# A change to a kernel

A Trainium2 kernel in raw Bass. Each change is traced through the code before it is run; then its result is given, and at the end why.

## The inputs

From the reference program:

~~~python
D_MODEL = 2048
BATCH = 1
SEQ = 256
DEPTH = 2
CHUNK = 64
N_MIXERS = 2
Q_BLOCK = 128
MLA_HEADS = 16
QK_NOPE = 128
QK_ROPE = 64
V_HEAD = 128
Q_LORA = 512
KV_LORA = 512
ROPE_THETA = 10000.0
MLA_QK = QK_NOPE + QK_ROPE
MLA_WIDTH = MLA_HEADS * V_HEAD
MLA_IN = Q_LORA + KV_LORA + QK_ROPE + MLA_WIDTH
ML_HEADS = 8
ML_QK = 128
ML_V = 256
ML_QK_WIDTH = ML_HEADS * ML_QK
ML_WIDTH = ML_HEADS * ML_V
CONV_W = 4
ML_IN = 2 * ML_QK_WIDTH + 2 * ML_WIDTH + 2 * ML_HEADS + ML_WIDTH
ALPHA = (2 * DEPTH) ** 0.25
BETA = (8 * DEPTH) ** -0.25
EPS = 1e-6
DEPTH_2 = 1
HEAD_DIM = 128
N_HEADS_A = D_MODEL // 256
N_KV_A = max(1, N_HEADS_A // 4)
N_HEADS_B = D_MODEL // 256
GRID_W = 64
NA_ROWS = 8
NA_COLS = 16
ROPE_AXIS_DIM = HEAD_DIM // 2
D_FF = -(-(8 * D_MODEL) // (3 * 256)) * 256
NORM_EPS = 1e-6
D_IN = sum(IN_SPLITS)
_drawn_inputs = setup_inputs
def setup_inputs(seed=0):
    out = dict(first_inputs(seed))
    for name, value in second_inputs(seed + 1).items():
        if name != "x":
            out[name + "_2"] = value
    return out
def setup_inputs(seed=0):
    import zlib
    import numpy as np
    out = dict(_drawn_inputs(seed))
    spreads = {}
    factors = {'mla_q_norm': 8.0,
     'mla_kv_norm': 8.0,
     'ml_conv_b': 8.0,
     'ml_head_norm': 8.0,
     'b_ada_2': 3.21,
     'norm1_w_2': 8.0,
     'q_norm_w_2': 8.0,
     'k_norm_w_2': 8.0,
     'nat_rpb_2': 8.0,
     'norm2_w_2': 3.644}
    for name, (base, spread) in spreads.items():
        noise = np.random.default_rng([zlib.crc32(name.encode()), seed]).standard_normal(out[name].shape)
        drawn = base * np.exp(spread * noise) if base else spread * noise
        out[name] = __import__('jax').numpy.asarray(drawn.astype(out[name].dtype))
    for name, factor in factors.items():
        out[name] = (out[name] * factor).astype(out[name].dtype)
    return out
~~~

## The kernel

This version passes the check below. Parts that the changes do not touch are left out, as marked.

~~~python
from contextlib import ExitStack
import concourse.bass as bass
from concourse import mybir
import numpy as np
ALU = mybir.AluOpType
ACT = mybir.ActivationFunctionType
AX_X = mybir.AxisListType.X
F32 = mybir.dt.float32
F32R = mybir.dt.float32r
I32 = mybir.dt.int32
P = 128
SEQ = 256
TOK = SEQ // P
D = 2048
KD = D // P
COLS = 1024
HALF = 512
RING = 4
EPS = 1e-6
NEG = -3.0e38
MLA_H, NOPE, ROPE, LORA = 16, 128, 64, 512
MLA_SCALE = float(NOPE + ROPE) ** -0.5
ALPHA = 4.0 ** 0.25
ML_H, ML_QK, ML_V = 8, 128, 256
ML_SCALE = float(ML_QK) ** -0.5
TAPS = 4
N_A, N_KV, HD = 8, 2, 128
GRID_W, NA_COLS, REL_R, REL_C = 64, 16, 6, 31
# ... lines 29 to 33 left out
for _name, _n in (("q_norm", 4), ("kv_norm", 4), ("ln_w0", 16), ("ln_b0", 16), ("head_norm", 16), ("conv_w", 64),
                  ("conv_b", 16), ("norm1", 16), ("norm2", 16), ("c", 16)):
# ... lines 36 to 38 left out
for _name, _n in (("ident", 128), ("inv_freq", 32), ("causal", 256), ("window", 64), ("toeplitz", 191),
                  ("cos", 128), ("sin", 128), ("select", 1024)):
    CONST[_name] = (sum(n for _, n in CONST.values()), _n)
N_CONST = sum(n for _, n in CONST.values())
B_C = 0
B_Z = B_C + 16
# ... lines 45 to 48 left out
B_MO = B_V + 8
B_CONV = B_MO + 32
B_VOZ = B_CONV + 32
B_LO = B_VOZ + 96
B_QA = B_LO + 32
B_KVA = B_QA + 16
B_QB = B_KVA + 8
B_KB = B_QB + 16
B_VB = B_KB + 16
B_MERGE = B_VB + 16
B_WO = B_MERGE + 96
B_FFN = B_WO + 32
# ... lines 61 to 82 stand in the diff
              "mlk": B_VOZ, "lo0": B_LO + 16, "lo1": B_QA, "qa": B_KVA, "kva": B_QB, "qb": B_KB, "kb": B_VB,
              "vb": B_MERGE, "wo0": B_WO + 16, "wo1": B_FFN, "down0": B_DOWN + KF, "down1": B_DOWN + 2 * KF}
for _n, _name in enumerate(("mv0", "mv1", "mo_0", "mo_1", "mz0", "mz1")):
    LAST_BLOCK[_name] = B_VOZ + 16 * (_n + 1)
for _q in range(2):
    for _name, _end in (("ga", 16), ("oa", 24), ("gb", 40), ("ob", 48)):
        LAST_BLOCK[f"{_name}{_q}"] = B_MERGE + 48 * _q + _end
# ... lines 90 to 97 stand in the diff
            "mo_0": 8, "mo_1": 9, "mz0": 10, "mz1": 11,
            "qa": 12, "kva": 13, "qb": 14, "kb": 15, "vb": 16, "ga0": 17, "gb0": 18, "ga1": 19,
            "gb1": 20, "wo0": 21, "wo1": 22, "ffn0": 23}
N_UNITS = len(ADA_UNIT)
def two_block_kernel(nc, positions, x, xT, pack, const, gate_b, qk_norm, rpbT, mla_w_in, mla_w_qb, mla_w_kvb,
# ... lines 103 to 106 left out
    with ExitStack() as ctx:
        def at(name, kb, shape, dt=F32):
            return nc.alloc_sbuf_tensor_at(name, shape, dt, offset=BASE + int(kb * K))
# ... lines 110 to 114 left out
        XH = at("XH", 48, [P, KD, SEQ], F32R)
        XL = at("XL", 64, [P, KD, SEQ], F32R)
# ... lines 117 to 122 left out
        small_raw = at("small_raw", 128, [P, KD, ROPE])
        small_hi = at("small_hi", 132, [P, KD, ROPE], F32R)
        small_lo = at("small_lo", 136, [P, KD, ROPE], F32R)
# ... lines 126 to 135 left out
        qrT = at("qrT", 184, [P, MLA_H // 2, SEQ])
        rope_tmp = at("rope_tmp", 128, [P, 2, HALF])
# ... lines 138 to 147 left out
        oz = at("oz", 176.5, [P, TOK, D])
# ... lines 149 to 155 stand in the diff
        qaT = at("qaT", 144, [P, N_A, SEQ])
# ... lines 157 to 164 left out
        kaT = at("kaT", 180, [P, N_KV, SEQ])
        na_bias = at("na_bias", 182, [P, GRID_W, N_A, REL_R])
# ... lines 167 to 175 left out
        tmp = at("tmp", 200, [P, COLS])
        ident = at("ident", 204, [P, P])
# ... lines 178 to 188 left out
        nmax2 = at("nmax2", 206.96875, [P, 32])
# ... lines 190 to 207 stand in the diff
        gF = at("gF", 132, [8, SEQ])
        gM = at("gM", 133, [8, SEQ])
        causal = at("causal", 134, [P, SEQ])
        G_col = at("G_col", 135, [P, TOK, ML_H])
# ... lines 212 to 224 stand in the diff
        block_done = sem("block_done")
        turn_done = sem("turn_done")
        tile_split = sem("tile_split")
        taps_done = sem("taps_done")
        product_done = sem("product_done")
        freed_sem = {"act": sem("act_freed"), "dve": sem("dve_freed"), "split": tile_split, "taps": taps_done,
# ... lines 231 to 237 left out
        def ev(name):
            if name not in events:
                events[name] = sem("e_" + name)
            return events[name]
        def att_sems(tag):
            return {n: sem(f"{tag}_{n}") for n in ("scored", "maxed", "exped", "turned", "copied", "summed", "scaled",
# ... lines 244 to 249 left out
            return pk[:, o:o + 1]
# ... lines 251 to 257 stand in the diff
        def landed(n, j):
# ... lines 259 to 261 left out
        def acc_part(u):
            vec, part = u // 4, (u % 4) * HALF
# ... lines 264 to 266 left out
        flat = "p a b -> p (a b)"
# ... lines 268 to 345 left out
        def _(pool):
            def load(name, dst, src):
                pool.dma_start(dst, src).then_inc(ev(name), 16)
            def cst(name, p0=0, p1=P):
                o, n = CONST[name]
                return const[p0:p1, o:o + n]
# ... lines 352 to 382 left out
            pool.wait_ge(*complete("qrT"))
            load("rows0", *bcast(row_w[:, :], ln_w[0:1, :]))
# ... lines 385 to 395 stand in the diff
            pool.wait_ge(M2["lo"], 16)
            load("rows1", *bcast(row_w[:, :], ln_w[1:2, :]))
            load("rows1", *bcast(row_b[:, :], ln_b[1:2, :]))
            load("tables2", cos2[:, :, :].rearrange(flat), cst("cos"))
# ... lines 400 to 411 stand in the diff
            init_acc(3, acc_g[:, :], 5 * D, D, 4)
            ada_units(12, N_UNITS)
            pool.wait_ge(*complete("ffn10"))
            load("final_row", *bcast(final_row[:, :], final_w))
        @block.scalar
        def _(act):
            own = [0]
            def link(ins):
                own[0] += 1
                ins.then_inc(s_act, 1)
                act.wait_ge(s_act, own[0])
# ... lines 423 to 430 left out
            def rest(n0, nb):
                c0 = landed(n0, 0)
                with act.Fori(1, nb // RING) as g:
                    for j in range(RING):
                        hi_block(RING * g + (n0 + j), j, 16 * g + c0)
            def turn(name):
                act.wait_ge(*complete(name))
                return grp(name)
            def each_tok(name, dst, func=None, scale=1.0, width=COLS, src=lambda ap: ap):
                turn(name)
                for tok in range(TOK):
                    if func is not None:
                        ins = nc.scalar.activation(dst(tok), src(T(name, tok, width)), func)
                    elif scale != 1.0:
                        ins = nc.scalar.mul(dst(tok), src(T(name, tok, width)), scale)
                    else:
                        ins = nc.scalar.copy(dst(tok), src(T(name, tok, width)))
                ins.then_inc(freed_sem["act"], 1)
            def whole(name, dst, scale=1.0, width=4 * HALF):
                g = turn(name)
                src = ps[:, g:g + width]
                (nc.scalar.mul(dst, src, scale) if scale != 1.0 else nc.scalar.copy(dst, src)) \
                    .then_inc(freed_sem["act"], 1)
            def operand_full(names, event, gain, shift):
                for n, name in enumerate(names):
# ... lines 456 to 466 stand in the diff
                        u = i - 2
# ... lines 468 to 472 left out
                        nc.scalar.copy(prT[:, u % 2, 0:nk], ps[:, b:b + nk]).then_inc(S["copied"], 1)
# ... lines 474 to 493 left out
            nc.scalar.copy(small_hi[:, :, :], small_raw[:, :, :]).then_inc(ev("small_hi"), 1)
            first4(B_Z)
            act.wait_ge(ev("angles"), 1)
            nc.scalar.activation(sin_t[:, :, :], rot[:, :, :], ACT.Sin).then_inc(ev("sincos"), 1)
            nc.scalar.activation(cos_t[:, :, :], ang[:, :, :], ACT.Sin).then_inc(ev("sincos"), 1)
            g = turn("c")
            for i in range(4):
                if i >= 2:
# ... lines 502 to 510 stand in the diff
            each_tok("z1", lambda t: z_tok[:, t, COLS:], ACT.Silu)
# ... lines 512 to 536 left out
            for q, name in enumerate(("mlq", "mlk")):
                first4((B_CONV + 16, B_VOZ)[q])
                g = turn(name)
                for k in range(8):
                    f = 8 * q + k
                    nc.scalar.activation(conv_tmp[:, k, :], ps[:, g + k * SEQ:g + (k + 1) * SEQ], ACT.Identity,
                                         scale=col("conv_w", 3 * 16 + f), bias=col("conv_b", f)) \
                      .then_inc(ev("last_tap"), 1)
                for k in range(8):
                    act.wait_ge(taps_done, 8 * q + k + 1)
# ... lines 547 to 555 stand in the diff
                each_tok(name, lambda t: mv[:, t, 4 * q:4 * q + 4, 0:ML_V],
                         src=lambda ap: ap.rearrange("p (h e) -> p h e", e=ML_V))
# ... lines 558 to 560 left out
            nc.scalar.activation(ge[:, :], ge[:, :], ACT.Ln, bias=1.0).then_inc(ev("log1p"), 1)
            rest(B_VOZ + 16, 16)
            act.wait_ge(ev("stabiliser"), 1)
            nc.scalar.activation(gF[:, :], gF[:, :], ACT.Exp, scale=-1.0).then_inc(ev("exp_m"), 1)
# ... lines 565 to 598 left out
            rest(B_LO, 16)
# ... lines 600 to 605 stand in the diff
                  .then_inc(ev("x_squares"), 1)
            whole("g1", g_row[:, :])
            act.wait_ge(freed_sem["dve"], FREED["ada1"][1])
# ... lines 609 to 669 left out
            def ffn_out(p, parity):
# ... lines 671 to 677 stand in the diff
                nc.scalar.copy(dst, tmp[:, :].rearrange("p (k t) -> p k t", k=4)).then_inc(ev("ffn_hi"), 1)
# ... lines 679 to 700 left out
        def _(dve):
            own = [0]
            def mark(ins):
                own[0] += 1
                ins.then_inc(s_dve, 1)
                return own[0]
            def after(n):
                dve.wait_ge(s_dve, n)
            def link(ins):
                after(mark(ins))
# ... lines 711 to 727 left out
            def rest(n0, nb, name=None, hooks=()):
                if name not in ADA_UNIT and not hooks:
                    with dve.Fori(1, nb // RING) as g:
                        for j in range(RING):
                            lo_block(RING * g + (n0 + j), j)
                    return
                k = 0
                for b in range(nb - RING):
                    lo_block(n0 + RING + b, b % RING)
                    while name in ADA_UNIT and k * (nb - RING) < 16 * (b + 1):
                        ada_block(ADA_UNIT[name], k)
                        k += 1
                    if b < len(hooks):
                        hooks[b]()
            def turn(name):
                dve.wait_ge(*complete(name))
                return grp(name)
            def free(ins):
                ins.then_inc(freed_sem["dve"], 1)
# ... lines 747 to 755 left out
            def rotate(out1, out2, x1, x2, c, s, t1, t2):
                mark(nc.vector.tensor_tensor(t1, x1, c, ALU.mult))
                link(nc.vector.tensor_tensor(t2, x2, s, ALU.mult))
                link(nc.vector.tensor_tensor(out1, t1, t2, ALU.subtract))
                mark(nc.vector.tensor_tensor(t1, x1, s, ALU.mult))
                link(nc.vector.tensor_tensor(t2, x2, c, ALU.mult))
                return nc.vector.tensor_tensor(out2, t1, t2, ALU.add)
# ... lines 763 to 771 left out
            def standardise(freed):
                after(own[0])
                dve.wait_ge(freed_sem["dve"], freed)
# ... lines 775 to 781 left out
                for tok in range(TOK):
# ... lines 783 to 794 stand in the diff
                    if i < units:
# ... lines 796 to 862 left out
            dve.wait_ge(ev("small_hi"), 1)
            nc.vector.tensor_tensor(small_lo[:, :, :], small_raw[:, :, :], small_hi[:, :, :].bitcast(F32),
                                    ALU.subtract).then_inc(ev("small_lo"), 1)
# ... lines 866 to 869 left out
            for i in range(4):
# ... lines 871 to 887 stand in the diff
                nc.vector.scalar_tensor_tensor(out=CL[:, k, :], in0=ps[:, g + k * SEQ:g + (k + 1) * SEQ],
                                               scalar=col("q_norm", k) if k < 4 else col("kv_norm", k - 4),
                                               in1=CH[:, k, :].bitcast(F32), op0=ALU.mult, op1=ALU.subtract) \
                  .then_inc(tile_split, 1)
# ... lines 892 to 926 left out
                def do():
                    tok = i // 2
                    if i == 0:
                        dve.wait_ge(ev("rows0"), 32)
                        dve.wait_ge(*complete("x1Tb"))
                    if i % 2:
                        dve.wait_ge(ev("x1_rows"), i)
                    nc.vector.tensor_tensor(X[:, tok, :], X[:, tok, :], (row_b if i % 2 else row_w)[:, :],
                                            ALU.add if i % 2 else ALU.mult).then_inc(ev("x1_rows"), 1)
# ... lines 936 to 939 left out
            for q, name in enumerate(("mlq", "mlk")):
# ... lines 941 to 943 left out
                for s in range(1, TAPS):
                    for k in range(8):
# ... lines 946 to 954 left out
                        ins.then_inc(taps_done, 1) if s == TAPS - 1 else mark(ins)
# ... lines 956 to 973 stand in the diff
            dve.wait_ge(ev("log1p"), 1)
# ... lines 975 to 980 left out
            nc.vector.tensor_tensor(gF[:, :], gF[:, :], gM[:, :], ALU.add).then_inc(ev("stabiliser"), 1)
# ... lines 982 to 1057 left out
            first4(B_LO + 16)
            residual("lo0", 0)
# ... lines 1060 to 1065 stand in the diff
            for tok in range(TOK):
                link(nc.vector.tensor_tensor(X[:, tok, :], X[:, tok, :], row_w[:, :], ALU.mult))
                nc.vector.tensor_tensor(X[:, tok, :], X[:, tok, :], row_b[:, :], ALU.add).then_inc(ev("x2_rows"), 1)
# ... lines 1069 to 1096 left out
                def gain():
                    link(nc.vector.tensor_tensor(x, x, qkn[:, which, :].unsqueeze(1).broadcast_to([P, heads, HD]),
                                                 ALU.mult))
# ... lines 1100 to 1121 left out
            def wait_tables():
                dve.wait_ge(ev("tables2"), 64)
                dve.wait_ge(freed_sem["act"], FREED["qa"][1])
            def wait_kva():
                dve.wait_ge(freed_sem["act"], FREED["kva"][1])
            steps = []
# ... lines 1128 to 1132 left out
            rest(B_QB, 16, "qb", [wait_tables] + steps[0:10])
            first4(B_KB)
# ... lines 1135 to 1158 stand in the diff
                    i0 = 2 - 2 * blk
# ... lines 1160 to 1230 left out
            def ffn_blocks(p, g0, g1):
# ... lines 1232 to 1236 left out
                else:
# ... lines 1238 to 1244 stand in the diff
                dve.wait_ge(ev("ffn_hi"), p + 1)
                sl = (slice(None), slice(4 * p, 4 * p + 4) if isinstance(p, int) else bass.ds(4 * p, 4), slice(None))
                nc.vector.tensor_tensor(FL[sl], tmp[:, :].rearrange("p (k t) -> p k t", k=4), FH[sl].bitcast(F32),
                                        ALU.subtract).then_inc(ev("ffn_lo"), 1)
# ... lines 1249 to 1273 left out
        @block.tensor
# ... lines 1275 to 1283 stand in the diff
                ins.then_inc(turn_done, 1)
            def token_major(name, n0, nb, H, L, need=None, width=COLS, per_block=1, close=True):
                g = start(name)
                for b in range(nb):
                    j = b % RING
                    pe.wait_ge(lo_ready, n0 + b + 1)
                    for sub in range(per_block):
                        k = b * per_block + sub
                        if need is not None:
                            pe.wait_ge(*need(k))
                        for tok in range(TOK):
                            xh, xl = (m[:, k, tok * P:(tok + 1) * P] for m in (H, L))
                            for x, w, first in ((xh, hi, k == 0), (xh, lo, False), (xl, hi, False)):
                                for c in range(COLS // per_block // HALF):
                                    o = g + (2 * tok + c) * HALF
                                    c0 = (sub + c) * HALF
                                    ins = mm(ps[:, o:o + HALF], x, w[:, j, c0:c0 + HALF], start=first,
                                             stop=(k == nb * per_block - 1 and x is xl), skip_group_check=True)
                    ins.then_inc(block_done, 1)
            def feature_block(g, k, j, H, L, first, last):
                for m in range(8):
                    for w, x, lead in ((hi, H, True), (hi, L, False), (lo, H, False)):
                        o = g + m * SEQ
# ... lines 1307 to 1318 stand in the diff
                    with pe.Fori(1, nb // RING) as gg:
# ... lines 1320 to 1338 stand in the diff
                for o, src in tiles:
# ... lines 1340 to 1386 left out
                        ins.then_inc(S["backed"], 1)
# ... lines 1388 to 1396 stand in the diff
            token_major("qr", B_QR, 4, CH, CL)
# ... lines 1398 to 1405 left out
            pe.wait_ge(ev("k_roped"), 1)
            transposes("krT", [(tok * P, krr_tok[:, tok].rearrange(flat)) for tok in range(TOK)])
            pe.wait_ge(freed_sem["act"], FREED["krT"][1])
# ... lines 1409 to 1416 left out
            token_major("mo1", B_MO + 16, 16, XH, XL)
# ... lines 1418 to 1434 stand in the diff
            pe.wait_ge(ev("exp_m"), 1)
# ... lines 1436 to 1484 left out
            def ada_columns(name, units):
                g = start(name)
                pe.wait_ge(ada_used, 16 * units)
                for vec in range(2):
                    for k in range(KD):
                        o = g + 16 * vec + k
                        ins = mm(ps[:, o:o + 1], acc_s[:, vec, k * P:(k + 1) * P], ones[:, 0:1], start=True, stop=True,
                                 skip_group_check=True)
                done(ins)
            def ada_row(name, units):
                g = start(name)
                pe.wait_ge(ada_used, 16 * units)
                for n in range(4):
# ... lines 1498 to 1509 stand in the diff
            token_major("vb", B_VB, 16, XH, XL)
# ... lines 1511 to 1527 stand in the diff
                t = slice(blk * P, (blk + 1) * P)
# ... lines 1529 to 1542 left out
            pe.wait_ge(freed_sem["dve"], FREED["ob1"][1])
            transposes("mTa", operand_tiles(merged, 0))
            transposes("mTb", operand_tiles(merged, 8))
            token_major("wo0", B_WO, 16, XH, XL, lambda k: (tile_split, SPLIT_BASE["mTa"] + k // 2 + 1))
            token_major("wo1", B_WO + 16, 16, XH, XL)
            ada_columns("ada2", 20)
# ... lines 1549 to 1563 stand in the diff
                            feature_block(g, RING * kg + j, j, lambda k: XH[:, bass.ds(k, 1), :].rearrange(flat),
                                          lambda k: XL[:, bass.ds(k, 1), :].rearrange(flat), False, True)
                four(0, True)
# ... lines 1567 to 1574 stand in the diff
                    ffn_pass(2 * i + (1 + s), 1 - s)
# ... lines 1576 to 1578 left out
def shape_constants():
    c = np.zeros((P, N_CONST), np.float32)
    def put(name, value, rows=P):
        o, n = CONST[name]
        c[:rows, o:o + n] = np.asarray(value, np.float32).reshape(rows, n)
    put("ident", np.eye(P))
    put("inv_freq", np.tile(10000.0 ** (-np.arange(0, ROPE, 2) / ROPE), (P, 1)))
    p, t = np.arange(P)[:, None], np.arange(SEQ)[None]
    put("causal", np.where(p <= t, 0.0, NEG))
    qc, kc = (np.arange(P) % GRID_W)[:, None], np.arange(GRID_W)[None]
    start = np.clip(qc - NA_COLS // 2, 0, GRID_W - NA_COLS)
    put("window", np.where((kc >= start) & (kc < start + NA_COLS), 0.0, NEG))
    toep = np.zeros((64, 191))
# ... lines 1592 to 1598 stand in the diff
                          (tok % GRID_W).astype(np.float32)[:, None] * inv], axis=1).astype(np.float64)
# ... lines 1600 to 1604 left out
def kernel(**inputs):
# ... lines 1606 to 1613 left out
            "c": cols(i["c_2"][0])}
# ... lines 1615 to 1621 stand in the diff
        "ml_w_in": i["ml_w_in"], "ml_w_out": i["ml_w_out"], "ln_w": i["ln_w"], "ln_b": i["ln_b"],
# ... lines 1623 to 1638 left out
~~~

## The check

Each version is built for the chip and then run in the instruction-level simulator with its race detector on. The run must end, and the outputs must be finite and agree with the reference within bounds. A version can fail by a data race, a semaphore race, a deadlock, NaN or inf, wrong values, a read of memory that it has not written, or a refusal by the build. The simulator fills memory that was never written with NaN and refuses most reads of bytes that still belong to an earlier tile.

## Change 1, to the kernel above

~~~diff
--- before.py
+++ after.py
@@ -61,22 +61,27 @@
 B_DOWN = B_FFN + 16 * FFN_PASSES
 N_BLOCKS = B_DOWN + 2 * KF
 TURN_PLAN = (
-    "c:dve kr:act z0:act z1:act cT:split8 qn0:act qn1:act qr:act kn0:dve kn1:dve v0:act v1:act qrT:act krT:act "
-    "mo0:dve mo1:dve x1Ta:split8 x1Tb:split8 mlq:taps8 mlk:taps8 gates:act mv0:act gT:dve mv1:act mo_0:act mo_1:act "
-    "mz0:act mz1:act lo0:dve lo1:dve ada1:dve g1:act hTa:split8 hTb:split8 qa:act kva:act qb:act kb:act vb:act "
-    "qaT:act kaT:act biasa:dve biasb:dve ga0:act oa0:dve gb0:act ob0:dve ga1:act oa1:dve gb1:act ob1:dve "
-    "mTa:split4 mTb:split4 wo0:dve wo1:dve ada2:dve h2Ta:split8 h2Tb:split8").split() \
+    "c:dve kr:act krt@1:act z0@0:act z1@1:act cT:split8 qn0:act qn1:act qr:act kn0:dve kn1:dve v0:act v1:act qrT:act krT:act "
+    "mo0:dve mo1:dve x1Ta:split4 x1Tb:split4 mlq:taps8 mlk:taps8 gates:dve mv0:act mv1:act mo_0:act mo_1:act "
+    "mz0:act mz1:act lo0@0:dve lo1:dve biasa:act biasb:act ada1:dve g1:act hTa:split4 hTb:split4 qa:act kva:act qb:act kb:act vb:act "
+    "qaT:act kaT:act ga0:act oa0:dve gb0:act ob0:dve ga1:act oa1:dve gb1:act ob1:dve "
+    "mTa:split4 mTb:split4 wo0:dve wo1:dve ada2:dve h2Ta:split4 h2Tb:split4").split() \
     + [f"ffn{i}:product1" for i in range(FFN_PASSES)] + ["g2:act", "down0:dve", "down1:dve"]
-TURN = {}
+GROUP = {}
+LAST_IN_GROUP = {}
 FREED = {}
 SPLIT_BASE = {}
 _total = {"act": 0, "dve": 0, "split": 0, "taps": 0, "product": 0}
-for _t, _entry in enumerate(TURN_PLAN):
+_group, _last = 1, {0: None, 1: None}
+for _entry in TURN_PLAN:
     _name, _who = _entry.split(":")
+    _name, _, _at = _name.partition("@")
+    _group = int(_at) if _at else 1 - _group
+    GROUP[_name], LAST_IN_GROUP[_name] = _group, _last[_group]
+    _last[_group] = _name
     _kind = _who.rstrip("0123456789")
     SPLIT_BASE[_name] = _total[_kind]
     _total[_kind] += int(_who[len(_kind):] or 1)
-    TURN[_name] = _t
     FREED[_name] = (_kind, _total[_kind])
 LAST_BLOCK = {"c": B_Z, "z0": B_Z + 16, "z1": B_QN, "qn0": B_QN + 4, "qn1": B_QR, "qr": B_KN, "kn0": B_KN + 4,
               "kn1": B_V, "v0": B_V + 4, "v1": B_MO, "mo0": B_MO + 16, "mo1": B_CONV, "mlq": B_CONV + 16,
@@ -90,8 +95,7 @@
 for _p in range(FFN_PASSES):
     LAST_BLOCK[f"ffn{_p}"] = B_FFN + 16 * (_p + 1)
 TURN_COUNT = {}
-for _entry in TURN_PLAN:
-    _name = _entry.split(":")[0]
+for _name in GROUP:
     if _name not in LAST_BLOCK:
         TURN_COUNT[_name] = len(TURN_COUNT) + 1
 ADA_UNIT = {"z0": 0, "z1": 1, "mo0": 2, "mo1": 3, "mlq": 4, "mlk": 5, "mv0": 6, "mv1": 7,
@@ -149,7 +153,7 @@
         z_tmp = at("z_tmp", 136, [P, TOK, COLS])
         decay = at("decay", 192.5, [P, 2, 384])
         select = at("select", 195.5, [8, ML_H, P])
-        h_norm = at("h_norm", 144, [P, TOK, D])
+        h_norm = at("h_norm", 160, [P, TOK, D])
         qa_tok = at("qa_tok", 128, [P, TOK, N_A, HD])
         yaL = at("yaL", 128, [P, N_A, SEQ], F32R)
         g_row = at("g_row", 136, [P, D])
@@ -190,18 +194,18 @@
         rsum2 = at("rsum2", 207.09375, [P, 32])
         rinv2 = at("rinv2", 207.21875, [P, 32])
         kr_tok = at("kr_tok", 104, [P, TOK, ROPE])
+        krf = at("krf", 106.5, [ROPE, SEQ])
         krr_tok = at("krr_tok", 104.5, [P, TOK, 2, ROPE])
         krT = at("krT", 105.5, [P, SEQ])
-        ang = at("ang", 106.5, [P, TOK, 32])
-        rot = at("rot", 106.75, [P, TOK, 32])
-        turns_n = at("turns_n", 107, [P, TOK, 32])
-        cos_t = at("cos_t", 107.25, [P, TOK, 32])
-        sin_t = at("sin_t", 107.5, [P, TOK, 32])
-        pos_i = at("pos_i", 107.75, [P, TOK], I32)
-        pos_f = at("pos_f", 107.78125, [P, TOK])
-        inv_freq = at("inv_freq", 107.8125, [P, 32])
-        gate_tok = at("gate_tok", 128, [P, TOK, 16])
-        gate_bias = at("gate_bias", 128.25, [8, 2])
+        ang = at("ang", 107.5, [P, TOK, 32])
+        rot = at("rot", 107.75, [P, TOK, 32])
+        turns_n = at("turns_n", 108, [P, TOK, 32])
+        cos_t = at("cos_t", 108.25, [P, TOK, 32])
+        sin_t = at("sin_t", 108.5, [P, TOK, 32])
+        pos_i = at("pos_i", 108.75, [P, TOK], I32)
+        pos_f = at("pos_f", 108.78125, [P, TOK])
+        inv_freq = at("inv_freq", 108.8125, [P, 32])
+        gate_bias = at("gate_bias", 128.25, [64, 1])
         gi = at("gi", 129, [8, SEQ])
         gf = at("gf", 130, [8, SEQ])
         ge = at("ge", 131, [8, SEQ])
@@ -212,13 +216,15 @@
         E_col = at("E_col", 135.0625, [P, TOK, ML_H])
         dens = at("dens", 135.125, [P, 16])
         dinv = at("dinv", 135.1875, [P, 16])
-        cos2 = at("cos2", 188, [P, TOK, HD // 2])
-        sin2 = at("sin2", 188.5, [P, TOK, HD // 2])
-        qkn = at("qkn", 189, [P, 2, HD])
+        cos2 = at("cos2", 144, [P, TOK, HD // 2])
+        sin2 = at("sin2", 144.5, [P, TOK, HD // 2])
+        qkn = at("qkn", 145, [P, 2, HD])
         window = at("window", 195.25, [P, GRID_W])
-        toep = at("toep", 194, [64, 191])
-        rel = at("rel", 195, [64, N_A, REL_R])
-        rope2 = at("rope2", 190, [P, 2, HALF])
+        toep = at("toep", 194, [P, 191])
+        toep_r = at("toep_r", 195.5, [P, 191], F32R)
+        rel = at("rel", 195, [P, N_A, REL_R])
+        rel_parts = at("rel_parts", 196.5, [P, N_A, REL_R], F32R)
+        rope2 = at("rope2", 146, [P, 2, HALF])
         ps = ctx.enter_context(nc.psum_tensor("ps", [P, 8 * HALF], F32))
         w_landed = [sem(f"w_landed{i}") for i in range(RING)]
         hi_ready, lo_ready = sem("hi_ready"), sem("lo_ready")
@@ -251,7 +257,7 @@
         def complete(name):
             return (block_done, LAST_BLOCK[name]) if name in LAST_BLOCK else (turn_done, TURN_COUNT[name])
         def grp(name):
-            return (TURN[name] % 2) * 4 * HALF
+            return GROUP[name] * 4 * HALF
         def T(name, tok, w=COLS):
             g = grp(name) + tok * 2 * HALF
             return ps[:, g:g + w]
@@ -385,11 +391,14 @@
             load("rows0", *bcast(row_b[:, :], ln_b[0:1, :]))
             ada_units(4, 5)
             pool.wait_ge(ev("x1_rows"), 4)
-            load("small2", small_raw[:, :, 0:16], ml_w_in[0][:, 6144:6160].rearrange("(k p) n -> p k n", p=P))
+            for half in range(2):
+                load("small2", small_raw[:, :, 32 * half:32 * half + 8],
+                     ml_w_in[0][:, 6144 + 8 * half:6152 + 8 * half].rearrange("(k p) n -> p k n", p=P))
             init_acc(1, acc_g[:, :], 2 * D, D, 2)
             ada_units(5, 6)
             pool.wait_ge(*complete("gates"))
-            load("gate_bias", gate_bias[:, :], gate_b)
+            for half in range(2):
+                load("gate_bias", gate_bias[32 * half:32 * half + 8, :], gate_b[8 * half:8 * half + 8, :])
             load("causal", causal[:, :], cst("causal"))
             load("select", select[:, :, :].rearrange(flat), cst("select", 0, 8))
             ada_units(6, 12)
@@ -400,12 +409,13 @@
             load("tables2", sin2[:, :, :].rearrange(flat), cst("sin"))
             load("tables2", qkn[:, 0, :], qk_norm[0:1, :].partition_broadcast(P))
             load("tables2", qkn[:, 1, :], qk_norm[1:2, :].partition_broadcast(P))
-            load("toep", toep[:, :], cst("toeplitz", 0, 64))
+            load("toep", toep[:, :], cst("toeplitz"))
             load("window", window[:, :], cst("window"))
             nc.gpsimd.memset(rel[:, :, :], 0.0).then_inc(ev("rel_zero"), 1)
             pool.wait_ge(ev("rel_zero"), 1)
-            load("rel", rel[0:31, :, :], rpbT[:, :, 5:11])
-            load("rel", rel[32:63, :, :], rpbT[:, :, 4:10])
+            for part in range(2):
+                load("rel", rel[64 * part:64 * part + 31, :, :], rpbT[:, :, 5:11])
+                load("rel", rel[64 * part + 32:64 * part + 63, :, :], rpbT[:, :, 4:10])
             pool.wait_ge(*complete("ada1"))
             init_acc(2, acc_s[:, :, :].rearrange(flat), 3 * D, 2 * D, 3)
             pool.wait_ge(*complete("g1"))
@@ -456,11 +466,13 @@
                     g = turn(name)
                     for k in range(8):
                         kk = 8 * n + k
-                        if kk >= 4:
-                            act.wait_ge(tile_split, SPLIT_BASE[names[0]] + kk - 3)
-                        nc.scalar.activation(tmp[:, (kk % 4) * SEQ:(kk % 4 + 1) * SEQ],
-                                             ps[:, g + k * SEQ:g + (k + 1) * SEQ], ACT.Identity,
-                                             scale=gain(kk), bias=shift(kk)).then_inc(ev(event), 1)
+                        if kk >= 4 and kk % 2 == 0:
+                            act.wait_ge(tile_split, SPLIT_BASE[names[0]] + kk // 2 - 1)
+                        ins = nc.scalar.activation(tmp[:, (kk % 4) * SEQ:(kk % 4 + 1) * SEQ],
+                                                   ps[:, g + k * SEQ:g + (k + 1) * SEQ], ACT.Identity,
+                                                   scale=gain(kk), bias=shift(kk))
+                        if kk % 2:
+                            ins.then_inc(ev(event), 1)
             def attention(S, units, pr, prT, nm, rs, keys, H):
                 for i in range(units + 6):
                     if 2 <= i < units + 2:
@@ -502,9 +514,11 @@
                     act.wait_ge(ev("c_squares"), i - 1)
                 nc.scalar.activation(tmp[:, (i % 2) * HALF:(i % 2 + 1) * HALF], ps[:, g + i * HALF:g + (i + 1) * HALF],
                                      ACT.Square, accum_out=ss[:, i:i + 1]).then_inc(ev("c_squares"), 1)
-            each_tok("kr", lambda t: kr_tok[:, t, :], width=ROPE)
+            act.wait_ge(*complete("kr"))
+            nc.scalar.copy(krf[:, :], ps[0:ROPE, grp("kr"):grp("kr") + SEQ]).then_inc(freed_sem["act"], 1)
             rest(B_Z, 16)
             first4(B_Z + 16)
+            each_tok("krt", lambda t: kr_tok[:, t, :], width=ROPE)
             each_tok("z0", lambda t: z_tok[:, t, 0:COLS], ACT.Silu)
             rest(B_Z + 16, 16)
             first4(B_QN)
@@ -547,9 +561,8 @@
                     nc.scalar.activation(qkT[:, k, q, :], conv_tmp[:, k, :], ACT.Silu).then_inc(ev("qk"), 1)
                 if q == 0:
                     rest(B_CONV + 16, 16)
-                    act.wait_ge(ev("small2"), 16)
-                    nc.scalar.copy(small_hi[:, :, 0:16], small_raw[:, :, 0:16]).then_inc(ev("small_hi"), 1)
-            each_tok("gates", lambda t: gate_tok[:, t, :], width=16)
+                    act.wait_ge(ev("small2"), 32)
+                    nc.scalar.copy(small_hi[:, :, :], small_raw[:, :, :]).then_inc(ev("small_hi"), 1)
             rest(B_VOZ, 16)
             first4(B_VOZ + 16)
             def v_out(name, q):
@@ -600,6 +613,18 @@
             first4(B_LO + 16)
             rest(B_LO + 16, 16)
             first4(B_QA)
+            act.wait_ge(ev("toep"), 16)
+            nc.scalar.copy(toep_r[:, :], toep[:, :]).then_inc(ev("toep_r"), 1)
+            act.wait_ge(ev("rel"), 64)
+            nc.scalar.copy(rel_parts[:, :, :], rel[:, :, :]).then_inc(ev("rel_hi"), 1)
+            for name, kc0, kc1 in (("biasa", 0, 40), ("biasb", 40, GRID_W)):
+                g = turn(name)
+                for c0 in range(kc0, kc1, 10):
+                    n = min(10, kc1 - c0)
+                    o = g + (c0 - kc0) // 10 * HALF
+                    ins = nc.scalar.copy(na_bias[:, c0:c0 + n].rearrange("p c h i -> p (c h i)"),
+                                         ps[:, o:o + n * N_A * REL_R])
+                ins.then_inc(freed_sem["act"], 1)
             for tok in range(TOK):
                 act.wait_ge(ev("x2_rows"), tok + 1)
                 nc.scalar.activation(h_norm[:, tok, :], X[:, tok, :], ACT.Square, accum_out=ss[:, tok:tok + 1]) \
@@ -671,7 +696,7 @@
                 act.wait_ge(block_done, 16 * p + (B_FFN + 16))
                 if not isinstance(p, int) or p > 0:
                     act.wait_ge(ev("ffn_lo"), p)
-                g = ((TURN["ffn0"] + parity) % 2) * 4 * HALF
+                g = ((GROUP["ffn0"] + parity) % 2) * 4 * HALF
                 nc.scalar.activation(tmp[:, :], ps[:, g:g + COLS], ACT.Silu).then_inc(ev("ffn_silu"), 1)
                 act.wait_ge(product_done, p + 1)
                 dst = FH[:, 4 * p:4 * p + 4, :] if isinstance(p, int) else FH[:, bass.ds(4 * p, 4), :]
@@ -783,12 +808,12 @@
                     nc.vector.tensor_scalar(X[:, tok, :], X[:, tok, :], mvar[:, tok, 0:1], ry[:, tok:tok + 1],
                                             ALU.subtract, ALU.mult).then_inc(ev("normed"), 1)
             def split_operand(first, event):
-                for k in range(KD):
-                    src = tmp[:, (k % 4) * SEQ:(k % 4 + 1) * SEQ]
-                    dve.wait_ge(ev(event), k + 1)
-                    link(nc.vector.tensor_copy(XH[:, k, :], src))
-                    nc.vector.tensor_tensor(XL[:, k, :], src, XH[:, k, :].bitcast(F32), ALU.subtract) \
-                      .then_inc(tile_split, 1)
+                for k in range(0, KD, 2):
+                    src = tmp[:, (k % 4) * SEQ:(k % 4 + 2) * SEQ]
+                    h, l = (m[:, k:k + 2, :].rearrange(flat) for m in (XH, XL))
+                    dve.wait_ge(ev(event), k // 2 + 1)
+                    link(nc.vector.tensor_copy(h, src))
+                    nc.vector.tensor_tensor(l, src, h.bitcast(F32), ALU.subtract).then_inc(tile_split, 1)
             def attention(S, units, nm, rs, ri, yt, keys, prepare, gate, H, L):
                 inverse = {}
                 for i in range(units + 6):
@@ -871,17 +896,17 @@
                 ins = nc.vector.tensor_scalar(c_tok[:, i // 2, (i % 2) * LORA:(i % 2 + 1) * LORA],
                                               ps[:, g + i * HALF:g + (i + 1) * HALF], ry[:, i:i + 1], None, ALU.mult)
             free(ins)
-            dve.wait_ge(ev("sincos"), 2)
-            dve.wait_ge(freed_sem["act"], FREED["kr"][1])
-            t1, t2 = (rope_tmp[:, i, 0:64].rearrange("p (a b) -> p a b", a=TOK) for i in range(2))
-            link(rotate(krr_tok[:, :, 0, 0:32], krr_tok[:, :, 0, 32:64], kr_tok[:, :, 0:32], kr_tok[:, :, 32:64],
-                        cos_t[:, :, :], sin_t[:, :, :], t1, t2))
-            nc.vector.tensor_copy(krr_tok[:, :, 1, :], krr_tok[:, :, 0, :]).then_inc(ev("k_roped"), 1)
             dve.wait_ge(ev("c_act"), 1)
             rest(B_Z, 16, "z0")
             first4(B_Z + 16)
             rest(B_Z + 16, 16, "z1")
             first4(B_QN)
+            dve.wait_ge(ev("sincos"), 2)
+            dve.wait_ge(freed_sem["act"], FREED["krt"][1])
+            t1, t2 = (rope_tmp[:, i, 0:64].rearrange("p (a b) -> p a b", a=TOK) for i in range(2))
+            link(rotate(krr_tok[:, :, 0, 0:32], krr_tok[:, :, 0, 32:64], kr_tok[:, :, 0:32], kr_tok[:, :, 32:64],
+                        cos_t[:, :, :], sin_t[:, :, :], t1, t2))
+            nc.vector.tensor_copy(krr_tok[:, :, 1, :], krr_tok[:, :, 0, :]).then_inc(ev("k_roped"), 1)
             g = turn("cT")
             for k in range(8):
                 dve.wait_ge(ev("c_hi"), (k | 1) + 1)
@@ -956,18 +981,18 @@
                 if q == 0:
                     rest(B_CONV + 16, 16, "mlk")
                     dve.wait_ge(ev("small_hi"), 2)
-                    nc.vector.tensor_tensor(small_lo[:, :, 0:16], small_raw[:, :, 0:16],
-                                            small_hi[:, :, 0:16].bitcast(F32), ALU.subtract) \
+                    nc.vector.tensor_tensor(small_lo[:, :, :], small_raw[:, :, :], small_hi[:, :, :].bitcast(F32),
+                                            ALU.subtract) \
                       .then_inc(ev("small_lo"), 1)
             for tok in range(TOK):
                 n_last = mark(nc.vector.memset(mv[:, tok, :, ML_V:ML_V + 1], 1.0))
             rest(B_VOZ, 16, "mv0")
             first4(B_VOZ + 16)
-            g = turn("gT")
-            dve.wait_ge(ev("gate_bias"), 16)
-            mark(nc.vector.tensor_scalar(gi[:, :], ps[0:8, g:g + SEQ], gate_bias[:, 0:1], None, ALU.add))
-            free(nc.vector.tensor_scalar(gf[:, :], ps[0:8, g + HALF:g + HALF + SEQ], gate_bias[:, 1:2], None, ALU.add))
-            dve.wait_ge(freed_sem["dve"], FREED["gT"][1])
+            g = turn("gates")
+            dve.wait_ge(ev("gate_bias"), 32)
+            mark(nc.vector.tensor_scalar(gi[:, :], ps[0:8, g:g + SEQ], gate_bias[0:8, :], None, ALU.add))
+            free(nc.vector.tensor_scalar(gf[:, :], ps[32:40, g:g + SEQ], gate_bias[32:40, :], None, ALU.add))
+            dve.wait_ge(freed_sem["dve"], FREED["gates"][1])
             link(nc.vector.tensor_scalar(ge[:, :], gf[:, :], -1.0, None, ALU.mult))
             nc.vector.tensor_tensor(ge[:, :], ge[:, :], gf[:, :], ALU.min).then_inc(ev("neg_abs"), 1)
             link(nc.vector.memset(gM[:, :], 1.0))
@@ -1060,6 +1085,9 @@
             rest(B_LO + 16, 16)
             first4(B_QA)
             residual("lo1", 1)
+            dve.wait_ge(ev("rel_hi"), 1)
+            nc.vector.tensor_tensor(rel_parts[64:, :, :], rel[64:, :, :], rel_parts[64:, :, :].bitcast(F32),
+                                    ALU.subtract).then_inc(ev("rel_parts"), 1)
             standardise(FREED["lo1"][1])
             dve.wait_ge(ev("normed"), 4)
             dve.wait_ge(ev("rows1"), 32)
@@ -1135,24 +1163,19 @@
             wait_kva()
             rest(B_KB, 16, "kb", steps[10:22])
             first4(B_VB)
-            rest(B_VB, 16, "vb", steps[22:])
+            def add_window(c0, c1):
+                def do():
+                    if c0 == 0:
+                        dve.wait_ge(ev("window"), 16)
+                        dve.wait_ge(freed_sem["act"], FREED["biasb"][1])
+                    v = na_bias[:, c0:c1].rearrange("p c h i -> p c (h i)")
+                    mark(nc.vector.tensor_tensor(
+                        v, v, window[:, c0:c1].unsqueeze(2).broadcast_to([P, c1 - c0, N_A * REL_R]), ALU.add))
+                return do
+            rest(B_VB, 16, "vb", steps[22:] + [add_window(16 * i, 16 * i + 16) for i in range(4)])
             first4(B_MERGE)
-            dve.wait_ge(ev("window"), 16)
+            after(own[0])
             dve.wait_ge(ev("qk_roped"), 4)
-            for name, kc0, kc1 in (("biasa", 0, 40), ("biasb", 40, GRID_W)):
-                g = turn(name)
-                for c0 in range(kc0, kc1, 10):
-                    n = min(10, kc1 - c0)
-                    o = g + (c0 - kc0) // 10 * HALF
-                    ins = nc.vector.tensor_tensor(
-                        na_bias[:, c0:c0 + n].rearrange("p c h i -> p c (h i)"),
-                        ps[:, o:o + n * N_A * REL_R].rearrange("p (c x) -> p c x", c=n),
-                        window[:, c0:c0 + n].unsqueeze(2).broadcast_to([P, n, N_A * REL_R]), ALU.add)
-                    if c0 + 10 < kc1:
-                        mark(ins)
-                free(ins)
-            after(own[0])
-            dve.wait_ge(freed_sem["dve"], FREED["biasb"][1])
             def add_bias(u, b, nk):
                 if u >= 16:
                     h, blk = (u - 16) // 2, u % 2
@@ -1238,7 +1261,7 @@
                     with dve.Fori(g0, g1) as g:
                         four(g)
             def ffn_out(p, parity):
-                g = ((TURN["ffn0"] + parity) % 2) * 4 * HALF
+                g = ((GROUP["ffn0"] + parity) % 2) * 4 * HALF
                 dve.wait_ge(ev("ffn_silu"), p + 1)
                 nc.vector.tensor_tensor(tmp[:, :], tmp[:, :], ps[:, g + COLS:g + 2 * COLS], ALU.mult) \
                   .then_inc(product_done, 1)
@@ -1275,9 +1298,8 @@
         def _(pe):
             mm = nc.tensor.matmul
             def start(name):
-                t = TURN[name]
-                if t >= 2:
-                    kind, n = FREED[TURN_PLAN[t - 2].split(":")[0]]
+                if LAST_IN_GROUP[name] is not None:
+                    kind, n = FREED[LAST_IN_GROUP[name]]
                     pe.wait_ge(freed_sem[kind], n)
                 return grp(name)
             def done(ins):
@@ -1307,12 +1329,12 @@
                         ins = mm(ps[:, o:o + SEQ], w[:, j, m * P:(m + 1) * P], x(k),
                                  start=first and lead and m % 2 == 0, stop=last and w is lo, skip_group_check=True)
                 ins.then_inc(block_done, 1)
-            def feature_major(name, n0, nb, H, L, need=None):
+            def feature_major(name, n0, nb, H, L, need=None, per=1):
                 g = start(name)
                 for j in range(RING):
                     pe.wait_ge(lo_ready, n0 + j + 1)
                     if need is not None:
-                        pe.wait_ge(need[0], need[1] + j + 1)
+                        pe.wait_ge(need[0], need[1] + j // per + 1)
                     feature_block(g, j, j, lambda k: H[:, k, :], lambda k: L[:, k, :], j == 0,
                                   nb == RING and j == RING - 1)
                 if nb > RING:
@@ -1320,19 +1342,16 @@
                         for j in range(RING):
                             pe.wait_ge(lo_ready, RING * gg + (n0 + j + 1))
                             if need is not None:
-                                pe.wait_ge(need[0], RING * gg + (need[1] + j + 1))
+                                pe.wait_ge(need[0], RING // per * gg + (need[1] + j // per + 1))
                             feature_block(g, RING * gg + j, j, lambda k: H[:, bass.ds(k, 1), :].rearrange(flat),
                                           lambda k: L[:, bass.ds(k, 1), :].rearrange(flat), False, True)
             def small_linear(name, n, count):
                 g = start(name)
                 pe.wait_ge(ev("small_lo"), count)
-                for tok in range(TOK):
-                    for k in range(KD):
-                        o = g + 2 * tok * HALF
-                        for x, w in ((XH, small_hi), (XH, small_lo), (XL, small_hi)):
-                            ins = mm(ps[:, o:o + n], x[:, k, tok * P:(tok + 1) * P], w[:, k, 0:n],
-                                     start=(k == 0 and x is XH and w is small_hi), stop=(k == KD - 1 and x is XL),
-                                     skip_group_check=True)
+                for k in range(KD):
+                    for w, x in ((small_hi, XH), (small_hi, XL), (small_lo, XH)):
+                        ins = mm(ps[0:n, g:g + SEQ], w[:, k, 0:n], x[:, k, :], start=(k == 0 and w is small_hi and x is XH),
+                                 stop=(k == KD - 1 and w is small_lo), skip_group_check=True)
                 done(ins)
             def transposes(name, tiles):
                 g = start(name)
@@ -1388,9 +1407,15 @@
             pe.wait_ge(ev("ones"), 1)
             token_major("c", B_C, 16, XH, XL, lambda k: (ev("x_lo"), k // 4 + 1))
             small_linear("kr", ROPE, 1)
-            for q in range(2):
-                token_major(f"z{q}", B_Z + 16 * q, 16, XH, XL)
+            token_major("z0", B_Z, 16, XH, XL)
+            g = start("krt")
             pe.wait_ge(ev("ident"), 16)
+            pe.wait_ge(freed_sem["act"], FREED["kr"][1])
+            for tok in range(TOK):
+                ins = nc.tensor.transpose(ps[:, g + 2 * tok * HALF:g + 2 * tok * HALF + ROPE],
+                                          krf[:, tok * P:(tok + 1) * P], ident[0:ROPE, 0:ROPE])
+            done(ins)
+            token_major("z1", B_Z + 16, 16, XH, XL)
             transposes("cT", operand_tiles(c_tok, 0))
             for q in range(2):
                 feature_major(f"qn{q}", B_QN + 4 * q, 4, CH, CL, (tile_split, 0))
@@ -1418,17 +1443,10 @@
             pe.wait_ge(ev("normed"), 2)
             transposes("x1Ta", operand_tiles(X, 0))
             transposes("x1Tb", operand_tiles(X, 8))
-            feature_major("mlq", B_CONV, 16, XH, XL, (tile_split, SPLIT_BASE["x1Ta"]))
+            feature_major("mlq", B_CONV, 16, XH, XL, (tile_split, SPLIT_BASE["x1Ta"]), 2)
             feature_major("mlk", B_CONV + 16, 16, XH, XL)
-            small_linear("gates", 16, 2)
+            small_linear("gates", 40, 2)
             token_major("mv0", B_VOZ, 16, XH, XL)
-            g = start("gT")
-            pe.wait_ge(freed_sem["act"], FREED["gates"][1])
-            for half in range(2):
-                for tok in range(TOK):
-                    o = g + half * HALF + tok * P
-                    ins = nc.tensor.transpose(ps[0:8, o:o + P], gate_tok[:, tok, 8 * half:8 * half + 8], ident[:, :])
-            done(ins)
             for n, name in enumerate(("mv1", "mo_0", "mo_1", "mz0", "mz1")):
                 token_major(name, B_VOZ + 16 * (n + 1), 16, XH, XL)
             pe.wait_ge(freed_sem["act"], FREED["mz1"][1])
@@ -1498,12 +1516,22 @@
                     ins = mm(ps[:, g + n * HALF:g + (n + 1) * HALF], ones[:, :], acc_g[:, n * HALF:(n + 1) * HALF],
                              start=True, stop=True, skip_group_check=True)
                 done(ins)
+            pe.wait_ge(ev("toep_r"), 1)
+            pe.wait_ge(ev("rel_parts"), 1)
+            for name, kc0, kc1 in (("biasa", 0, 40), ("biasb", 40, GRID_W)):
+                g = start(name)
+                for kc in range(kc0, kc1):
+                    o = g + (kc - kc0) // 10 * HALF + (kc - kc0) % 10 * N_A * REL_R
+                    c0 = GRID_W - 1 - kc
+                    ins = mm(ps[:, o:o + N_A * REL_R], toep_r[:, c0:c0 + P],
+                             rel_parts[:, :, :].rearrange(flat), start=True, stop=True, skip_group_check=True)
+                done(ins)
             ada_columns("ada1", 8)
             ada_row("g1", 12)
             pe.wait_ge(ev("h_normed"), 2)
             transposes("hTa", operand_tiles(h_norm, 0))
             transposes("hTb", operand_tiles(h_norm, 8))
-            token_major("qa", B_QA, 16, XH, XL, lambda k: (tile_split, SPLIT_BASE["hTa"] + k + 1))
+            token_major("qa", B_QA, 16, XH, XL, lambda k: (tile_split, SPLIT_BASE["hTa"] + k // 2 + 1))
             token_major("kva", B_KVA, 8, XH, XL, per_block=2)
             feature_major("qb", B_QB, 16, XH, XL)
             feature_major("kb", B_KB, 16, XH, XL)
@@ -1511,17 +1539,6 @@
             pe.wait_ge(ev("qk_roped"), 4)
             transposes("qaT", [(h * SEQ + tok * P, qa_tok[:, tok, h, :]) for h in range(N_A) for tok in range(TOK)])
             transposes("kaT", [(h * SEQ + tok * P, kva_tok[:, tok, h, :]) for h in range(N_KV) for tok in range(TOK)])
-            pe.wait_ge(ev("toep"), 16)
-            pe.wait_ge(ev("rel"), 32)
-            for name, kc0, kc1 in (("biasa", 0, 40), ("biasb", 40, GRID_W)):
-                g = start(name)
-                for kc in range(kc0, kc1):
-                    o = g + (kc - kc0) // 10 * HALF + (kc - kc0) % 10 * N_A * REL_R
-                    c0 = GRID_W - 1 - kc
-                    ins = mm(ps[:, o:o + N_A * REL_R], toep[:, c0:c0 + P],
-                             rel[:, :, :].rearrange(flat), start=True, stop=True, skip_group_check=True)
-                done(ins)
-            pe.wait_ge(freed_sem["dve"], FREED["biasb"][1])
             pe.wait_ge(freed_sem["act"], FREED["kaT"][1])
             def blk_operands(u):
                 h, blk = (u % 16) // 2, u % 2
@@ -1549,15 +1566,17 @@
             pe.wait_ge(ev("h_normed"), 4)
             transposes("h2Ta", operand_tiles(h_norm, 0))
             transposes("h2Tb", operand_tiles(h_norm, 8))
-            def ffn_pass(p, parity, need=None):
-                g = ((TURN["ffn0"] + parity) % 2) * 4 * HALF
-                if need is None:
+            def ffn_pass(p, parity, freed=None, tiles=None):
+                g = ((GROUP["ffn0"] + parity) % 2) * 4 * HALF
+                if freed is None:
                     pe.wait_ge(product_done, p - 1)
                 else:
-                    pe.wait_ge(*need)
+                    pe.wait_ge(tile_split, freed)
                 def four(kg, static):
                     for j in range(RING):
                         pe.wait_ge(lo_ready, 16 * p + (RING * kg + (B_FFN + j + 1)))
+                        if tiles is not None:
+                            pe.wait_ge(tile_split, 2 * kg + (tiles + j // 2 + 1))
                         if static:
                             feature_block(g, j, j, lambda k: XH[:, k, :], lambda k: XL[:, k, :], j == 0, False)
                         else:
@@ -1567,8 +1586,8 @@
                 with pe.Fori(1, KD // RING) as kg:
                     four(kg, False)
             base = SPLIT_BASE["h2Ta"]
-            ffn_pass(0, 0, (tile_split, base + KD))
-            ffn_pass(1, 1, (tile_split, base + KD))
+            ffn_pass(0, 0, base + 4, base)
+            ffn_pass(1, 1, base + 8)
             ffn_pass(2, 0)
             with pe.Fori(1, (FFN_PASSES - 1) // 2) as i:
                 for s in range(2):
@@ -1592,7 +1611,7 @@
     for half in range(2):
         for j in range(REL_C):
             toep[32 * half + j, GRID_W * half + 78 - j] = 1.0
-    put("toeplitz", toep, 64)
+    put("toeplitz", np.tile(toep, (2, 1)))
     inv = (np.float32(10000.0) ** (-np.arange(0, HD // 2, 2, dtype=np.float32) / (HD // 2))).astype(np.float32)
     tok = np.arange(SEQ)
     ang = np.concatenate([(tok // GRID_W).astype(np.float32)[:, None] * inv,
@@ -1615,7 +1634,7 @@
     args = {
         "positions": i["positions"].reshape(TOK, P).T, "x": i["x"], "xT": i["x"][0].T,
         "pack": np.concatenate([pack[n] for n in PACK], axis=1), "const": shape_constants(),
-        "gate_b": i["ml_gate_b"].reshape(2, ML_H).T,
+        "gate_b": i["ml_gate_b"].reshape(2 * ML_H, 1),
         "qk_norm": np.concatenate([i["q_norm_w_2"], i["k_norm_w_2"]], axis=0),
         "rpbT": i["nat_rpb_2"][0].transpose(2, 0, 1),
         "mla_w_in": i["mla_w_in"], "mla_w_qb": i["mla_w_qb"], "mla_w_kvb": i["mla_w_kvb"], "mla_w_out": i["mla_w_out"],
~~~

### Trace

**Step 1, the hunks in order.**
- Plan: adds `krt`, drops `gT`, moves `biasa/biasb` before `ada1`, makes `gates` dve and the bias turns act, and changes x1T, hT and h2T to `split4`. `GROUP` and `LAST_IN_GROUP` replace `TURN`.
- Addresses: `h_norm` 160; new `krf` 106.5; `ang`..`inv_freq` up 1 KiB; `gate_bias` [64,1]; `cos2/sin2/qkn/rope2` 144..150; `toep`, `rel` on 128 partitions; new `toep_r`, `rel_parts`.
- Pool: `small2` in two loads (cols 0:8, 32:40), `gate_bias` in two, `rel` in four.
- ACT: paired operand events, `krf` copy, `krt`, full `small_hi` copy, no `gates` copy, `toep_r`, `rel_parts`, bias evacuation.
- DVE: paired splits, k rotation moved, gates from PSUM rows 0 and 32, low part of `rel_parts`, `add_window` hooks.
- PE: `start`, `per`, transposed `small_linear`, `krt`, moved bias matmuls, `ffn_pass` waits.
- Host: `toep` tiled twice, `gate_b` [16,1].

**Step 2, groups.** From `_group = 1`: c 0, kr 1, krt 1, z0 0, z1 1, cT 0, qn0 1, and so on to krT 1, mo0 0, mlq 0, mlk 1, gates 0, mv0 1, mv1 0, mo_0 1, mo_1 0, mz0 1, mz1 0, lo0 0, lo1 1, biasa 0, biasb 1, ada1 0, g1 1, hTa 0, qa 0, vb 0, qaT 1, kaT 0, ga0 1, h2Ta 0, h2Tb 1, ffn0 0. Is a half overwritten before evacuation? `start` waits on `FREED[LAST_IN_GROUP]`: krt on kr, z0 on c, z1 on krt, lo0 on mz1, lo1 on mz0, biasa on lo0, biasb on lo1. The groups from krT to mlk and from ga0 on match the old parity.

**Step 3, counters against engine order.** The act plan runs kr 1, krt 2, z0 3, z1 4, and ACT frees them in that order. The bias turns stand between mz1 and g1 in both plan and ACT code. For dve, gates stands after mo1 and before lo0, also as executed. `turn_done`: kr 1, krt 2, cT 3; PE issues kr, krt, cT. Bias precedes ada1 on PE as in the plan. No count is off.

**Step 4, krt.** Could the early transpose deadlock? PE: c, kr, z0, krt, z1. krt waits `ident` and act≥1; ACT copies `krf` before `rest(B_Z, 16)`. ACT evacuates krt after `first4(B_Z + 16)`, which needs only z0's blocks to free ring slots. z1 waits act≥2. DVE performs `rest(B_Z+16)` before its k rotation and needs `hi` blocks there and, for the `z1` unit, Pool's loads. No cycle appears. The pool line loading `ident` is left out. Operands: `krf` [64,128] with `ident[0:64,0:64]` gives [128,64] at g and g+1024, exactly `T(name, tok, 64)`.

**Step 5, small_linear.** For kr: stationary `w[:,k,0:64]`, moving `x[:,k,:]` of 256 columns, output 64 rows × 256 in one bank. The start flag is only on the first matmul; the products hi·H, hi·L, lo·H remain. For gates n=40: rows 0..7 come from weight columns 0..7, rows 32..39 from columns 32..39. `6144 + 8*half` gives the i and f gates, and `gate_b` rows 0:8 and 8:16 land on partitions 0 and 32.
Columns 8..31 are not loaded now: are they NaN? The initial 64-column load wrote all of `small_raw`, and `rope_tmp` covers the same 4 KiB with finite rotations. They reach only rows 8..31, which nobody reads. DVE reads PSUM rows 32:40 with the scalar in the same quadrant, and writes partition 0. The start partitions are quadrant-aligned. `gate_bias` waits 32, two loads of 16.

**Step 6, paired splits.** ACT at kk=4 waits base+1: pair 0 has been read, freeing slots 0 and 1. kk=6 waits base+2; kk=14 waits base+6, which frees pair 5 (slots 2,3). DVE k=2 waits event 2, source slots 2,3. The even activation carries no increment; the Trainium skill's tensor-engine page calls ScalarE strict FIFO, so the odd one finishing follows it. PE mlq: j=0,1 base+1; gg=1, j=0 gives 2+1=3, tiles 4,5; gg=3, j=3 gives 6+2=8. qa uses `k // 2 + 1`. ffn0 waits base+4 for group 0 and then tile pairs; ffn1 waits base+8. All agree with eight increments.

**Step 7, bias matmul.** `toep` is one-hot and exact in F32R. `rel_parts` rows 0..63 hold the rounded part; rows 64..127 hold `rel` minus it, both starting at partition 64. The tiled `toep` adds the two. c0 runs 63..0, and c0+128 is at most 191. biasa fills four banks with 480 columns; biasb kc 40..63 gives 10, 10, 4. Each matmul both starts and stops, so clearing bits harms no sum. Waits: toep 16, rel 64, then `rel_hi`, `rel_parts`. Pool issues these loads before waiting on ada1, so no cycle forms.

**Step 8, memory overlap.** toep 194–194.75, rel 195–195.19, window 195.25–195.5, toep_r 195.5–196.25, rel_parts 196.5–196.69: disjoint. toep_r and rel_parts overlay `select`, na_bias (182–194) overlays `oz`; ACT writes them only after loads issued behind `pool.wait_ge(M2["lo"], 16)`, when that attention is over. The tables at 144–150 lie under `qaT` (144–152); PE waits `qk_roped` 4 before the qaT transposes, so ACT overwrites them after the last use. `h_norm` 160–176 clears the tables, kaT and na_bias. Its other neighbours, and whatever lies at 108–109, are in left-out lines.

**Step 9, window hooks.** `rest` runs hooks only for b in 0..11. Are `steps[22:]` plus four at most twelve? That needs at most 30 steps; the list's construction is left out, so this stays open. When they run, the first waits window and act FREED biasb, each add covers 16 columns, and `after(own[0])` precedes `add_bias`. PE no longer has its wait on `FREED["biasb"]` right before attention, but DVE alone consumes `na_bias`, in its own order. The attention's banks are covered by the wait on kaT.

**Step 10, weighing.** No printed line shows a fault. Residual doubts are the hook count (wrong values if adds are dropped) and unseen buffers near 108 and 160 (a race). The riskiest new access is ACT's early write of na_bias over `oz`, closed by `act.wait_ge(ev("toep"), 16)` behind Pool's `M2["lo"]` wait. The forecast is a pass.

Verdict before the run: it passes the check (chance of passing: 77 in 100).

### Result

The version read memory that it had not written, or went out of bounds.

~~~text
RuntimeError: Attempt to read data for sbuf tensor small_raw_60 (id: 17) accessed memory that's potentially conflicting with
  - row_w_63 (line 113, 
~~~

## Trying a fix

The message names a read of `small_raw_60` (id 17) whose bytes conflict with `row_w_63`, given with line 113; it is cut there. `small_raw` fills 128 to 132 KiB, and the address line of `row_w`, left out, likely covers it. Pool loads `rows0` into `row_w` after the first load of `small_raw`. After `x1_rows` reaches 4, `small2` writes only columns 0:8 and 32:40 of each `k`. The changed `nc.scalar.copy(small_hi[:, :, :], small_raw[:, :, :])` then reads all 64 columns, so 8:32 and 40:64 still belong to `row_w`. A repair must write every column read. Narrower copies would leave columns 8:32 unwritten in the operands of `small_linear("gates", 40, 2)`, so the two loads are widened to 32 columns each, which mends copy, subtraction and matmul together.

~~~diff
--- before.py
+++ after.py
@@ -393,6 +393,6 @@
             pool.wait_ge(ev("x1_rows"), 4)
             for half in range(2):
-                load("small2", small_raw[:, :, 32 * half:32 * half + 8],
-                     ml_w_in[0][:, 6144 + 8 * half:6152 + 8 * half].rearrange("(k p) n -> p k n", p=P))
+                load("small2", small_raw[:, :, 32 * half:32 * half + 32],
+                     ml_w_in[0][:, 6144 + 8 * half:6176 + 8 * half].rearrange("(k p) n -> p k n", p=P))
             init_acc(1, acc_g[:, :], 2 * D, D, 2)
             ada_units(5, 6)
~~~

Columns 0:32 come from 6144:6176 and 32:64 from 6152:6184, inside the 8208 input columns. Each gate keeps its place, and finite neighbours reach only PSUM rows 8 to 31, which nobody reads. Two loads still give 32 on `small2`, with no new semaphore. The main risk is a later fault that the early stop hid: the hook count in `vb`, or overlaps at 108, 144 or 160 KiB. A pass is more likely than not. Chance of passing: 75 in 100.

The patched version passed the check.

The pass confirms that filling all 64 columns cures the refused read, and that neither the hook count nor the address overlaps held a second fault for the check. It does not settle the guess at the left-out address line of `row_w`; the patched version was not run on a chip. The patch adds no wait and gives up only the narrowness of the two loads: 48 columns per `k` are fetched merely to be defined.

## Why change 1 failed

The deciding rule comes from the check's statement: most reads of bytes that still belong to another tile are refused, whatever values they hold. What counts is which tensor last wrote each byte that is read.

The kernel before the change was protected because its load, ACT's copy, DVE's subtract and the gates matmul all covered exactly columns 0:16.

On a chip (not run) the code indicates no harm. Stale columns 8..31 reach only PSUM rows 8..31, while DVE reads `ps[0:8, ...]` and `ps[32:40, ...]`. Columns 40..63 never enter the 40-column matmul.

The trace in hindsight. Step 5 went wrong. It asked "Columns 8..31 are not loaded now: are they NaN?" and closed on "The initial 64-column load wrote all of `small_raw`", adding that `rope_tmp` holds finite values there. Finiteness was the wrong test. The check also refuses bytes that belong to another tile, and the step itself had named another owner.

`rope_tmp = at("rope_tmp", 128, [P, 2, HALF])` is 4 KiB at the same offset as `small_raw`, and the k rotation writes into it between the two uses. That printed pair was reason enough to ask who owned the bytes, even with the address of `row_w` left out.

The step also overlooked columns 40..63, which the widened copies read though the matmul stops at 40. Its finding that rows 8..31 of the product go unread stands, but it bears on values, not on the refused read.

Step 10's "No printed line shows a fault" falls with it. The hook count and the `na_bias` overlay, held up as main risks, were not what the check reported, and the patched version passed with both as they were.

To carry over. When a change narrows or splits the load of a reused buffer while widening its readers, list each column read and find its writer since the last overlapping tensor was written. Finite old contents do not satisfy a check on ownership.
